# A change to a kernel

A Trainium2 kernel in Tile. Each change is traced through the code before it is run; then its result is given, and at the end why.

## The inputs

From the reference program:

~~~python
D_MODEL = 1024
BATCH = 1
SEQ = 1024
DEPTH = 1
DEC_BATCH = 1
DEC_SEQ = 64
PAST_LEN = 512
CHUNK = 64
N_META = 16
HEAD_DIM = 64
D_ATT = D_MODEL // 2
D_CONV = D_MODEL - D_ATT
N_HEADS = D_ATT // HEAD_DIM
N_KV = 2
GROUP = N_HEADS // N_KV
KV_DIM = N_KV * HEAD_DIM
WINDOW = 128
BAND_CHUNKS = -(-WINDOW // CHUNK) + 1
CONV_W = 31
RMS_EPS = 1e-6
LN_EPS = 1e-5
ATTN_SCALE = HEAD_DIM ** -0.5
SPLIT_IDX = [D_ATT, D_ATT + KV_DIM, D_ATT + 2 * KV_DIM, 2 * D_ATT + 2 * KV_DIM,
             2 * D_ATT + 2 * KV_DIM + 2 * D_CONV]
D_IN = 2 * D_ATT + 2 * KV_DIM + 3 * D_CONV
kernel_name = "hymba_swa_sink_conformer_conv_stream_step"
_drawn_inputs = setup_inputs
def setup_inputs(seed: int = 0) -> dict:
    key = jax.random.key(seed)
    ks = jax.random.split(key, 18)
    rows = min(WINDOW, PAST_LEN)
    f32 = jnp.float32
    nrm = lambda k, shp: jax.random.normal(k, shp, f32)
    return {
        "x_prompt": nrm(ks[0], (BATCH, SEQ, D_MODEL)),
        "x_sample": nrm(ks[1], (DEC_BATCH, DEC_SEQ, D_MODEL)),
        "cache_k": nrm(ks[2], (DEPTH, DEC_BATCH, rows, N_KV, HEAD_DIM)),
        "cache_v": nrm(ks[3], (DEPTH, DEC_BATCH, rows, N_KV, HEAD_DIM)),
        "state_conv": 0.5 * nrm(ks[4], (DEPTH, DEC_BATCH, CONV_W - 1, D_CONV)),
        "meta_tokens": nrm(ks[5], (N_META, D_MODEL)),
        "g_pre": 1.0 + 0.05 * nrm(ks[6], (DEPTH, D_MODEL)),
        "w_in": nrm(ks[7], (DEPTH, D_MODEL, D_IN)) * D_MODEL ** -0.5,
        "sinks": 0.5 * nrm(ks[8], (DEPTH, N_HEADS)),
        "g_att": 1.0 + 0.05 * nrm(ks[9], (DEPTH, D_ATT)),
        "conv_w": nrm(ks[10], (DEPTH, CONV_W, D_CONV)) * CONV_W ** -0.5,
        "ln_g": 1.0 + 0.05 * nrm(ks[11], (DEPTH, D_CONV)),
        "ln_b": 0.02 * nrm(ks[12], (DEPTH, D_CONV)),
        "w_pw": nrm(ks[13], (DEPTH, D_CONV, D_CONV)) * D_CONV ** -0.5,
        "g_conv": 1.0 + 0.05 * nrm(ks[14], (DEPTH, D_CONV)),
        "w_out": nrm(ks[15], (DEPTH, D_ATT + D_CONV, D_MODEL)) * (D_ATT + D_CONV) ** -0.5,
        "g_post": 1.0 + 0.05 * nrm(ks[16], (DEPTH, D_MODEL)),
    }
def setup_inputs(seed=0):
    import zlib
    import numpy as np
    out = dict(_drawn_inputs(seed))
    spreads = {}
    factors = {'sinks': 8.0, 'ln_b': 5.586}
    for name, (base, spread) in spreads.items():
        noise = np.random.default_rng([zlib.crc32(name.encode()), seed]).standard_normal(out[name].shape)
        drawn = base * np.exp(spread * noise) if base else spread * noise
        out[name] = __import__('jax').numpy.asarray(drawn.astype(out[name].dtype))
    for name, factor in factors.items():
        out[name] = (out[name] * factor).astype(out[name].dtype)
    return out
~~~

## The kernel

This version passes the check below.

~~~python
from contextlib import ExitStack, contextmanager
import numpy as np
import concourse.bass as bass
import concourse.tile as tile
from concourse import mybir
from concourse.masks import make_identity
from concourse._compat import with_exitstack
F32 = mybir.dt.float32
F32R = mybir.dt.float32r
AF = mybir.ActivationFunctionType
ALU = mybir.AluOpType
P = 128
D = 1024
SEQ = 1024
DEC = 64
META = 16
NTOK = SEQ + DEC + META
NQ = SEQ + DEC
KT = D // P
HD = 64
NH = 8
W = 31
LEFT = W - 1
UW = LEFT + SEQ + LEFT + DEC
HW = UW - LEFT
SOFF = SEQ + LEFT
CH = ((0, 384), (384, 768), (768, NTOK))
LNC = ((0, 280), (280, 560), (560, 840), (840, HW))
LNR = ((0, 384), (384, 768), (768, HW))
NCHUNK = SEQ // HD
MB = META + 2
PB = MB + 2 * HD
NKEY = 3 * HD + MB
RMS_EPS = 1e-6
LN_EPS = 1e-5
QT, AT, BT, GAT, GBT = 0, 4, 8, 12, 16
KM, VM = 20, 21
PW = 22
WORDER = [AT, BT, AT + 1, BT + 1, KM, AT + 2, BT + 2, VM, AT + 3, BT + 3] + [
    QT, QT + 1, QT + 2, QT + 3, GBT, GBT + 1, GBT + 2, GAT, GBT + 3, GAT + 1, GAT + 2, GAT + 3, PW, PW + 1]
@with_exitstack
def layer_kernel(ctx: ExitStack, tc: tile.TileContext, x, x_fm, w_in, w_pw, w_out, vec, g_post,
                 bias_in, cache_kT, cache_k, cache_v, stateT,
                 y_p, y_s, nk_p, nv_p, nc_p, nk_s, nv_s, nc_s):
    nc = tc.nc
    @contextmanager
    def prio(p):
        old = tc.cur_priority
        tc.cur_priority = p
        yield
        tc.cur_priority = old
    keep = tc.keep_in_program_order
    pinned = [True]
    class Engine:
        def __init__(self, engine):
            self.engine = engine
        def __getattr__(self, name):
            op = getattr(self.engine, name)
            def call(*a, **k):
                ins = op(*a, **k)
                return keep(ins) if pinned[0] else ins
            return call
    act, dve, pool = Engine(nc.scalar), Engine(nc.vector), Engine(nc.gpsimd)
    def mm(*a, **k):
        return tc.keep_in_program_order(nc.tensor.matmul(*a, **k))
    def tp(*a, **k):
        return tc.keep_in_program_order(nc.tensor.transpose(*a, **k))
    const = ctx.enter_context(tc.tile_pool(name="const", bufs=1))
    bigp = ctx.enter_context(tc.tile_pool(name="bigp", bufs=1))
    wp = ctx.enter_context(tc.tile_pool(name="wp", bufs=2))
    m4 = ctx.enter_context(tc.tile_pool(name="m4", bufs=2))
    sm = ctx.enter_context(tc.tile_pool(name="sm", bufs=2))
    psum = ctx.enter_context(tc.tile_pool(name="psum", bufs=1, space=bass.MemoryType.PSUM))
    def ps_tile(tag, bufs, name):
        return psum.tile([P, 512], F32, tag=tag, bufs=bufs, name=name)
    def chunks(ap):
        return ap.rearrange("p (c q) -> p c q", q=HD)
    def mm_ps(name):
        return ps_tile("mm", 3, name)
    def qtile(name, shape, dt=F32):
        return sm.tile(list(shape), dt, tag="qb", bufs=1, name=name)
    def any_ps(i, name):
        return ps_tile(*(("mm", 3), ("s", 2), ("pt", 2))[i % 3], name)
    def slot(tag, name, shape=(P, 1152), dt=F32):
        return m4.tile(list(shape), dt, tag=tag, bufs=4 if tag == "B" else 2, name=name)
    URG = -100000
    ident = const.tile([P, P], F32, name="ident")
    make_identity(nc, ident)
    ones_m = const.tile([P, P], F32, name="ones_m")
    dve.memset(ones_m, 1.0 / 512.0)
    small = const.tile([P, 21], F32, name="small")
    ra, rc = small[:, 0:9], small[:, 9:18]
    mhalf, zero, warm = (small[:, 18 + i:19 + i] for i in range(3))
    dve.memset(mhalf, -0.5)
    dve.memset(zero, 0.0)
    act.activation(warm, mhalf, AF.Sigmoid)
    vt = const.tile([P, 28 + 4 * W], F32, name="vec_t")
    bias = const.tile([P, 2, 4, NKEY], F32, name="bias")
    vE = const.tile([P, P], F32, name="vE")
    vO = const.tile([P, P], F32, name="vO")
    vtok = sm.tile([P, 9, P], F32, tag="vT", bufs=1, name="vtok")
    H = const.tile([P, 4, HW], F32, name="H")
    g_pre = vt[:, 0:8]
    g_ac = vt[:, 8:16]
    ln_g = vt[:, 16:20]
    ln_b = vt[:, 20:24]
    snk = vt[:, 24:28]
    def conv_w(i, j):
        return vt[:, 28 + i * W + j:29 + i * W + j]
    raws = {}
    halves = {}
    pre = {}
    def load_raw(p, parts=((0, KT),)):
        if p < len(WORDER) and (p not in raws or parts[0][0]):
            m = WORDER[p]
            src = w_in[m] if m < PW else w_pw[m - PW]
            if not parts[0][0]:
                raws[p] = wp.tile([P, KT, P], F32, tag="wraw", bufs=2, name=f"wraw{m}") if p != 2 else None
            for a, b in parts:
                if p == 2:
                    dst = halves[a] = sm.tile([P, 4, P], F32, tag="asq", bufs=2, name=f"wraw{m}_{a}")
                else:
                    dst = raws[p][:, a:b]
                nc.sync.dma_start(dst, src[:, a * P:b * P].rearrange("p (k c) -> p k c", c=P))
    def split_w(p, on_dve=False, dst=None, a=0, b=KT):
        m = WORDER[p]
        load_raw(p)
        if not a:
            pre[m] = dst or (wp.tile([P, KT, P], F32R, tag="whi", name=f"whi{m}"),
                             wp.tile([P, KT, P], F32R, tag="wlo", name=f"wlo{m}"))
        hi, lo = pre[m]
        raw, hi, lo = halves[a] if p == 2 else raws[p][:, a:b], hi[:, a:b], lo[:, a:b]
        if on_dve:
            dve.tensor_copy(hi, raw)
        else:
            act.activation(hi, raw, AF.Copy)
        pool.tensor_tensor(out=lo, in0=raw, in1=hi.bitcast(F32), op=ALU.subtract)
    def ahead(mi, n):
        p = WORDER.index(mi)
        if n == 0:
            load_raw(p + 2)
        if n == (0 if AT <= mi < BT else 2 if BT <= mi < GAT else 1):
            split_w(p + 1)
    KG = ((0, 3), (3, 6), (6, KT))
    xT = []
    xg = {}
    rbc = {}
    hoff = ((0, 0), (1344, 1344), (0, 384))
    rx = {}
    diag = {}
    xk = sm.tile([P, 1008], F32, tag="kT", bufs=1, name="xk")
    xs = sm.tile([P, 672], F32, tag="sq", bufs=1, name="xs")
    Hflat = H.rearrange("p a b -> p (a b)")
    def width(n):
        return CH[n][1] - CH[n][0]
    def load_x(n, g):
        w = width(n)
        a, b = KG[g]
        if g == 0:
            xT.append(bigp.tile([P, KT, 2, w], F32R, tag=f"big{n}", name=f"xT{n}"))
        t = slot(("T", "P", "B")[g], f"x{n}_{g}") if n < 2 else (xk, vtok.rearrange("p t c -> p (t c)"), xs)[g]
        xg[n, g] = t[:, :(b - a) * w].rearrange("p (k t) -> p k t", t=w)
        o = KT * CH[n][0]
        keep(nc.sync.dma_start(xg[n, g], x_fm[:, o + a * w:o + b * w].rearrange("p (k t) -> p k t", t=w)))
    def split_x(n, k):
        hi_x(n, k)
        lo_x(n, k)
    def hi_x(n, k):
        src = xg[n, k // 3][:, k % 3]
        hi = xT[n][:, k, 0, :]
        act.activation(hi, src, AF.Copy, scale=g_pre[:, k:k + 1])
    def lo_x(n, k):
        src = xg[n, k // 3][:, k % 3]
        hi, lo = xT[n][:, k, 0, :], xT[n][:, k, 1, :]
        dve.scalar_tensor_tensor(out=lo, in0=src, scalar=g_pre[:, k:k + 1], in1=hi.bitcast(F32),
                                 op0=ALU.mult, op1=ALU.subtract)
    def rstd_of(dst, ss, r, n):
        dve.tensor_scalar(out=ss[:r, 0:1], in0=ss[:r, 0:1], scalar1=1.0 / n, scalar2=RMS_EPS,
                                op0=ALU.mult, op1=ALU.add)
        pool.tensor_tensor(out=dst[:r], in0=ss[:r, 0:1], in1=mhalf[:r], op=ALU.pow)
    def sq_of(n, k):
        w = width(n)
        o = hoff[n][k // 4] + k * w
        return Hflat[:, o:o + w]
    def square_x(n, g):
        w = width(n)
        a, b = KG[g]
        for k0, k1 in ((a, b),) if n < 2 or g != 1 else ((a, a + 1), (a + 1, b)):
            o = hoff[n][k0 // 4]
            act.activation(Hflat[:, o + k0 * w:o + k1 * w],
                           xg[n, g][:, k0 - a:k1 - a].rearrange("p k t -> p (k t)"), AF.Square)
    def pair_x():
        pool.tensor_tensor(out=sq_of(0, 6), in0=sq_of(0, 6), in1=sq_of(0, 7), op=ALU.add)
    def sum_x(n):
        w = width(n)
        for h in (4, 2, 1):
            o = hoff[n][h // 4] + h * w
            pool.tensor_tensor(out=Hflat[:, :h * w], in0=Hflat[:, :h * w], in1=Hflat[:, o:o + h * w], op=ALU.add)
    def renorm(g):
        a, b = KG[g]
        xf = xg[0, g]
        for k in range(a, b):
            act.activation(xf[:, k - a], xf[:, k - a], AF.Copy, scale=g_pre[:, k:k + 1])
        pool.tensor_tensor(out=xf, in0=xf, in1=rbc[0].unsqueeze(1).broadcast_to([P, b - a, 384]), op=ALU.mult)
    def resplit(g):
        a, b = KG[g]
        xf = xg[0, g]
        hi, lo = xT[0][:, a:b, 0, :], xT[0][:, a:b, 1, :]
        act.activation(hi, xf, AF.Copy)
        pool.tensor_tensor(out=lo, in0=xf, in1=hi.bitcast(F32), op=ALU.subtract)
    def add_x(n, g):
        a, b = KG[g]
        if n == 0:
            b = min(b, 7)
        for k in range(max(a, 1), b):
            dve.tensor_tensor(out=sq_of(n, 0), in0=sq_of(n, 0), in1=sq_of(n, k), op=ALU.add)
    def x_tiles(n):
        w = width(n)
        return [(j, o, min(P, w - o)) for j, o in enumerate(range(0, w, P))]
    def stat_x(n):
        ps = ps_tile("pt", 2, f"xs{n}")
        r = rx[n] = sm.tile([P, 4], F32, tag="rln", bufs=2, name=f"rx{n}")
        dve.memset(r, 1.0)
        for j, o, w in x_tiles(n):
            mm(ps[:w, 2 * j:2 * j + 2], lhsT=sq_of(n, 0)[:, o:o + w], rhs=ones_m[:, 0:2], start=True, stop=True)
        for j, o, w in x_tiles(n):
            dve.tensor_scalar(out=r[:w, j:j + 1], in0=ps[:w, 2 * j:2 * j + 1], scalar1=512.0 / D,
                              scalar2=RMS_EPS, op0=ALU.mult, op1=ALU.add)
        pool.tensor_tensor(out=r[:, :3], in0=r[:, :3], in1=mhalf.broadcast_to([P, 3]), op=ALU.pow)
    def diag_x(n):
        r = rx[n]
        diag[n] = sm.tile([P, 384], F32, tag="gate", bufs=7, name=f"xd{n}")
        for j, o, w in x_tiles(n):
            dve.tensor_scalar(out=diag[n][:, o:o + w], in0=ident[:, :w], scalar1=r[:, j:j + 1],
                              scalar2=512.0, op0=ALU.mult, op1=ALU.mult)
    def bcast_x(n):
        w = width(n)
        ps = ps_tile("pt", 2, f"xr{n}")
        mm(ps[:, :w], lhsT=ones_m, rhs=diag[n][:, :w], start=True, stop=True)
        rbc[n] = ps[:, :w]
        if n == 0:
            rbc[n] = sm.tile([P, 384], F32, tag="gate", bufs=7, name="rbc")
            act.activation(rbc[n], ps[:, :w], AF.Copy)
    def scale_x(n, g):
        a, b = KG[g]
        dve.tensor_tensor(out=xg[n, g], in0=xg[n, g],
                          in1=rbc[n].unsqueeze(1).broadcast_to([P, b - a, width(n)]), op=ALU.mult)
    KS = [(k, s) for k in range(KT) for s in range(3)]
    SK = [(k, s) for k in range(KT) for s in range(2)] + [(k, 2) for k in range(KT)]
    HK = [(k, s) for k in range(KT) for s in (0, 2, 1)]
    def unit(mi, n, done, seq=None, ps=None):
        c0, c1 = CH[n]
        if mi not in (KM, VM) and not (AT <= mi < GAT):
            c1 = min(c1, NQ)
        wd = c1 - c0
        box = []
        first = seq is not None
        seq = seq or (KS if n else SK)
        def step(k, s):
            def go():
                if not box:
                    box.append(ps_tile(ps, 2, f"g{mi}_{n}") if ps else mm_ps(f"g{mi}_{n}"))
                    if not first:
                        ahead(mi, n)
                hi, lo = pre[mi]
                lw, part = ((hi, 0), (hi, 1), (lo, 0))[s]
                mm(box[0][:, :wd], lhsT=lw[:, k, :], rhs=xT[n][:, k, part, :wd],
                   start=((k, s) == seq[0]), stop=((k, s) == seq[-1]))
                if (k, s) == seq[-1]:
                    with prio(URG):
                        done(box[0], n, c0, c1)
            return go
        return [step(k, s) for k, s in seq]
    queue = []
    taps = []
    pace = [8.6, 0]
    def tick():
        if taps:
            pace[1] += 1
            if pace[1] >= pace[0]:
                pace[1] -= pace[0]
                f, j = taps.pop(0)
                f(j)
    def fill(k):
        for _ in range(min(k, len(queue))):
            queue.pop(0)()
            tick()
    def drain():
        fill(len(queue))
    def ucols(c0, c1):
        out = []
        for a, b, off in ((0, SEQ, LEFT), (SEQ, NQ, 2 * LEFT), (NQ, NTOK, LEFT - NTOK)):
            s, e = max(c0, a), min(c1, b)
            if s < e:
                out.append((s, e, s + off))
        return out
    us = {}
    late = []
    def ab_units(i, seqs=(None,) * 3, ps=None):
        out = []
        pas = {}
        def start():
            us[i] = u = slot("B", f"u{i}")
            dve.memset(u[:, 0:LEFT - META], 0.0)
            nc.sync.dma_start(u[:, LEFT + SEQ:LEFT + SEQ + LEFT], stateT[:, i, :])
        def done_a(ps, n, c0, c1):
            if n == 0:
                start()
            pas[n] = ps
        def done_b(pb, n, c0, c1):
            if n or i > 1:
                sg = new_sg(n)
                act.activation(sg[:, :c1 - c0], pb[:, :c1 - c0], AF.Sigmoid)
                glu(sg, n, c0, c1)
                return
            box = []
            def first():
                sg = new_sg(n)
                box.append(sg)
                dve.tensor_tensor(out=sg, in0=pb[:, :384], in1=rbc[0], op=ALU.mult)
                act.activation(sg, sg, AF.Sigmoid)
            def second():
                dve.tensor_tensor(out=box[0], in0=box[0], in1=rbc[0], op=ALU.mult)
                glu(box[0], n, c0, c1)
            late.extend((first, second))
        def new_sg(n):
            return sm.tile([P, 384], F32, tag="gate", bufs=7, name=f"sg{i}_{n}")
        def glu(sg, n, c0, c1):
            u = us[i]
            for s, e, o in ucols(c0, c1):
                dve.tensor_tensor(out=u[:, o:o + e - s], in0=pas[n][:, s - c0:e - c0],
                                        in1=sg[:, s - c0:e - c0], op=ALU.mult)
            if n == 2:
                conv(i)
        for n in range(3):
            out.append((unit(AT + i, n, done_a, seqs[n], None if n else ps),
                        unit(BT + i, n, done_b, seqs[n], None if n else ps)))
        return out
    def conv_outs(i):
        u = us[i]
        ps = ps_tile("pt", 2, f"uo{i}")
        tp(ps[:LEFT, 0:P], u[:, SEQ:SEQ + LEFT], ident)
        tp(ps[:LEFT, P:2 * P], u[:, UW - LEFT:UW], ident)
        so = sm.tile([P, 2 * P], F32, tag="gate", bufs=7, name=f"uso{i}")
        act.activation(so[:LEFT], ps[:LEFT, :2 * P], AF.Copy)
        nc.sync.dma_start(nc_p[:, i * P:(i + 1) * P], so[:LEFT, 0:P])
        nc.sync.dma_start(nc_s[:, i * P:(i + 1) * P], so[:LEFT, P:2 * P])
    def conv(i):
        u = us[i]
        h = H[:, i, :]
        def tap(j):
            if j == 0:
                keep(dve.tensor_scalar(out=h, in0=u[:, 0:HW], scalar1=conv_w(i, 0), scalar2=None,
                                             op0=ALU.mult))
            else:
                keep(dve.scalar_tensor_tensor(out=h, in0=u[:, j:j + HW], scalar=conv_w(i, j), in1=h,
                                                    op0=ALU.mult, op1=ALU.add))
        taps.extend([(tap, j) for j in range(W)])
    def gtile(name):
        return sm.tile([P, 384], F32, tag="gate", bufs=7, name=name)
    rln = {}
    def ln_pre(n):
        a, b = LNR[n]
        hc = H[:, :, a:b]
        t = sqc[:, a:b]
        dve.tensor_tensor(out=t, in0=hc[:, 0], in1=hc[:, 1], op=ALU.add)
        dve.tensor_tensor(out=t, in0=t, in1=hc[:, 2], op=ALU.add)
        dve.tensor_tensor(out=t, in0=t, in1=hc[:, 3], op=ALU.add)
    def ln_mean(n):
        a, b = LNR[n]
        w = b - a
        hc = H[:, :, a:b]
        mu = mm_ps(f"mu{n}")
        mm(mu[:, :w], lhsT=ones_m, rhs=sqc[:, a:b], start=True, stop=True)
        dve.tensor_tensor(out=hc, in0=hc, in1=mu[:, :w].unsqueeze(1).broadcast_to([P, 4, w]),
                                op=ALU.subtract)
        v = sqc[:, a:b]
        act.activation(v, hc[:, 0], AF.Square)
        for i in range(1, 4):
            q = gtile(f"vq{n}_{i}")[:, :w]
            act.activation(q, hc[:, i], AF.Square)
            pool.tensor_tensor(out=v, in0=v, in1=q, op=ALU.add)
    def ln_tiles(n):
        a, b = LNR[n]
        return [(j, o, min(P, b - a - o)) for j, o in enumerate(range(0, b - a, P))]
    def ln_var(n):
        a, b = LNR[n]
        ps = mm_ps(f"var{n}")
        r = rln[n] = sm.tile([P, 4], F32, tag="rln", bufs=2, name=f"rln{n}")
        dve.memset(r, 1.0)
        for j, o, w in ln_tiles(n):
            mm(ps[:w, 2 * j:2 * j + 2], lhsT=sqc[:, a + o:a + o + w], rhs=ones_m[:, 0:2], start=True, stop=True)
        for j, o, w in ln_tiles(n):
            dve.tensor_scalar(out=r[:w, j:j + 1], in0=ps[:w, 2 * j:2 * j + 1], scalar1=LN_EPS,
                                    scalar2=None, op0=ALU.add)
        nt = len(ln_tiles(n))
        pool.tensor_tensor(out=r[:, :nt], in0=r[:, :nt], in1=mhalf.broadcast_to([P, nt]), op=ALU.pow)
    def ln_diag(n):
        a, b = LNR[n]
        d = sqc[:, a:b]
        for j, o, wt in ln_tiles(n):
            dve.tensor_scalar(out=d[:, o:o + wt], in0=ident[:, :wt], scalar1=rln[n][:, j:j + 1],
                                    scalar2=512.0, op0=ALU.mult, op1=ALU.mult)
    def ln_scale(n):
        a, b = LNR[n]
        w = b - a
        hc = H[:, :, a:b]
        ps = mm_ps(f"rstd{n}")
        mm(ps[:, :w], lhsT=ones_m, rhs=sqc[:, a:b], start=True, stop=True)
        dve.tensor_tensor(out=hc, in0=hc, in1=ps[:, :w].unsqueeze(1).broadcast_to([P, 4, w]),
                                op=ALU.mult)
    def silu(n):
        a, b = LNC[n]
        for i in range(4):
            act.activation(H[:, i, a:b], H[:, i, a:b], AF.Silu, scale=ln_g[:, i:i + 1], bias=ln_b[:, i:i + 1])
    def split_z(n):
        a, b = LNC[n]
        w = b - a
        hc = H[:, :, a:b]
        zh = slot("T", f"zh{n}", (P, 4, 280), F32R)
        zl = slot("P", f"zl{n}", (P, 4, 280), F32R)
        dve.tensor_copy(zh[:, :, :w], hc)
        dve.tensor_tensor(out=zl[:, :, :w], in0=hc, in1=zh[:, :, :w].bitcast(F32), op=ALU.subtract)
        zs[n] = zh, zl
    def pointwise(n, m, wpw):
        a, b = LNC[n]
        w = b - a
        zh, zl = zs[n]
        hi, lo = wpw[m // 2]
        off = 4 * (m % 2)
        ps = any_ps(4 * n + m, f"pw{n}_{m}")
        for s, (lw, z) in enumerate(((hi, zh), (lo, zh), (hi, zl))):
            for k in range(4):
                mm(ps[:, :w], lhsT=lw[:, off + k, :], rhs=z[:, k, :w],
                   start=(k == 0 and s == 0), stop=(k == 3 and s == 2))
        with prio(URG):
            dve.tensor_tensor(out=H[:, m, a:b], in0=ps[:, :w], in1=gbs[m][:, a:b], op=ALU.mult)
            if m == 0:
                act.activation(sqc[:, a:b], ps[:, :w], AF.Square)
            else:
                t = sm.tile([P, 384], F32, tag="gate", bufs=7, name=f"csq{n}_{m}")
                act.activation(t[:, :w], ps[:, :w], AF.Square)
                pool.tensor_tensor(out=sqc[:, a:b], in0=sqc[:, a:b], in1=t[:, :w], op=ALU.add)
    def row_rstd(src, r, dst, name, ps):
        for o in range(0, P, r):
            mm(ps[o:o + r, 0:2], lhsT=src, rhs=ones_m[:, 0:2], start=True, stop=True)
        r = P
        t = sm.tile([P, 1], F32, tag="rr", bufs=2, name=name + "t")
        dve.tensor_scalar(out=t[:r], in0=ps[:r, 0:1], scalar1=RMS_EPS, scalar2=None,
                                op0=ALU.add)
        pool.tensor_tensor(out=dst[:r], in0=t[:r], in1=mhalf[:r], op=ALU.pow)
    asq = {}
    att = {}
    kqs = {}
    def split_keys():
        kx = sm.tile([P, 2, 4 * PB + NKEY], F32R, tag="sq", bufs=1, name="kx")
        ky = sm.tile([P, 2, 2 * HD + 4 * PB], F32R, tag="kT", bufs=1, name="ky")
        meta = kTb[:, NQ:NTOK]
        half = 4 * 2 * HD
        def pairs(t, a, lo, hi):
            return t[:, a:a + 4 * PB].rearrange("p (b w) -> p b w", w=PB)[:, :, lo:hi]
        for t, o, a, more in ((kx, 0, 0, ((4 * PB, kc), (4 * PB + 2 * HD, meta), (4 * PB + 2 * HD + MB, kTb[:, SEQ:NQ]))),
                              (ky, half, 2 * HD, ((0, kTb[:, half - 2 * HD:half]),))):
            hi, lo = t[:, 0], t[:, 1]
            todo = [(kTb[:, o:o + half].rearrange("p (b w) -> p b w", w=2 * HD),
                     *(pairs(u, a, MB, PB) for u in (hi, lo))),
                    (meta.unsqueeze(1).broadcast_to([P, 4, META]), *(pairs(u, a, 0, META) for u in (hi, lo)))]
            todo += [(src, *(u[:, c:c + src.shape[1]] for u in (hi, lo))) for c, src in more]
            for src, h, l in todo:
                act.activation(h, src, AF.Copy)
                dve.tensor_tensor(out=l, in0=src, in1=h.bitcast(F32), op=ALU.subtract)
            for u in (hi, lo):
                pool.tensor_copy(pairs(u, a, META, MB), zero.unsqueeze(1).broadcast_to([P, 4, 2]))
                if t is kx:
                    c = 4 * PB + 2 * HD + META
                    pool.tensor_copy(u[:, c:c + 2], zero.broadcast_to([P, 2]))
        return kx, ky
    def window(c):
        if c == NCHUNK:
            return kxy[0], 4 * PB, 0
        if c < 2:
            return kxy[0], 0, HD * (2 - c)
        o = PB * ((c - 2) // 2) + HD * (c % 2)
        return (kxy[0], o + MB, 0) if c < 8 else (kxy[1], o - 3 * PB, 0)
    def att_prep(c):
        qs = kqs[c] = sm.tile([P, 2, 4, HD], F32R, tag="qs", bufs=2, name=f"qs{c}")
        act.activation(qs[:, 0], qb[:, c], AF.Copy)
        dve.tensor_tensor(out=qs[:, 1], in0=qb[:, c], in1=qs[:, 0].bitcast(F32), op=ALU.subtract)
    def att_scores(c):
        kt, k0, lo = window(c)
        qs = kqs.pop(c)
        sps = [ps_tile("s", 2, f"s{c}_{g}") for g in range(2)]
        for j in range(2):
            for n, (kp, qp) in enumerate(((0, 0), (0, 1), (1, 0))):
                for g in range(2):
                    gs = slice(g * HD, (g + 1) * HD)
                    mm(sps[g][:, j * 256 + lo:j * 256 + NKEY],
                       lhsT=qs[gs, qp, 2 * j:2 * j + 2, :].rearrange("p t q -> p (t q)"),
                       rhs=kt[gs, kp, k0:k0 + NKEY - lo], start=n == 0, stop=n == 2)
        T = slot("T", f"T{c}", (P, 4, NKEY))
        st = sm.tile([P, 12], F32, tag="st", bufs=2, name=f"st{c}")
        att[c] = lo, T
        for j in range(2):
            for g in range(2):
                i = 2 * g + j
                keep(dve.tensor_tensor_reduce(
                    out=T[:, i, lo:], in0=sps[g][:, j * 256 + lo:j * 256 + NKEY],
                    in1=bias[:, c % 2, i, lo:], scale=-0.125, scalar=3.0e38, op0=ALU.add, op1=ALU.min,
                    accum_out=st[:, i:i + 1]))
        def exps():
            for i in (0, 2, 1, 3):
                act.activation(T[:, i, lo:], T[:, i, lo:], AF.Exp, scale=-1.0,
                               bias=st[:, i:i + 1], accum_out=st[:, 4 + i:5 + i])
        def norm():
            keep(dve.reciprocal(st[:, 8:12], st[:, 4:8]))
            for i in range(4):
                keep(dve.tensor_scalar(out=T[:, i, lo:], in0=T[:, i, lo:],
                                             scalar1=st[:, 8 + i:9 + i], scalar2=None, op0=ALU.mult))
        return exps, norm
    avs = {}
    def att_v(c):
        if c % 2 == 0:
            nc.sync.dma_start(vE[MB:MB + HD], vtok[:HD, c // 2])
            avs[c] = [(NKEY, vE)]
            if c:
                avs[c].insert(0, (2 * HD, vcache if c == NCHUNK else vtok[:, c // 2 - 1]))
        else:
            if c > 1:
                nc.sync.dma_start(vO[:HD], vtok[HD:, c // 2 - 1])
            avs[c] = [(HD + MB, vO if c > 1 else vE), (NKEY, vtok[:, c // 2])]
    def att_transpose(c):
        lo, T = att[c]
        pt = slot("P", f"PT{c}", (P, 2, 512))
        att[c] = []
        for n, (end, v) in enumerate(avs.pop(c)):
            k = end - lo
            ps = ps_tile("pt", 2, f"p{'ab'[n]}{c}")
            for i in range(4):
                tp(ps[:k, i * P:(i + 1) * P], T[:, i, lo:end], ident)
            if n == 0 or c == NCHUNK or c < 8:
                act.activation(pt[:k, n, :], ps[:k, :], AF.Copy)
            else:
                dve.tensor_copy(pt[:k, n, :], ps[:k, :])
            att[c].append((k, v, pt[:, n]))
            lo = end
    def att_values(c):
        sample = c == NCHUNK
        av = ps_tile("av", 1, f"av{c}")
        last = len(att[c]) - 1
        for n, (k, v, pt) in enumerate(att[c]):
            for g in range(2):
                mm(av[g * HD:(g + 1) * HD, :256], lhsT=v[:k, g * HD:(g + 1) * HD],
                   rhs=pt[:k, g * 256:(g + 1) * 256], start=n == 0, stop=n == last)
        av4 = av[:, :256].rearrange("p (t q) -> p t q", t=4)
        act.activation(qb[:, c], av4, AF.Copy)
        Tt = c // 2
        if Tt not in asq:
            asq[Tt] = sm.tile([P, 4, P], F32, tag="asq", bufs=2, name=f"asq{Tt}")
        o = (c % 2) * HD
        act.activation(asq[Tt][:, :, o:o + HD], qb[:, c], AF.Square)
        if c % 2 or sample:
            w = HD if sample else P
            s = asq[Tt]
            pool.tensor_tensor(out=s[:, 0:2, :w], in0=s[:, 0:2, :w], in1=s[:, 2:4, :w], op=ALU.add)
            pool.tensor_tensor(out=s[:, 0, :w], in0=s[:, 0, :w], in1=s[:, 1, :w], op=ALU.add)
    def att_stats(Tt):
        w = HD if Tt == 8 else P
        row_rstd(asq[Tt][:, 0, :w], w, ra[:, Tt:Tt + 1], f"ra{Tt}", mm_ps(f"ra{Tt}"))
    warm_ps = ps_tile("av", 1, "warm_ps")
    for _ in range(11):
        mm(warm_ps[:, :P], lhsT=ident, rhs=ident, start=True, stop=True)
    keep(nc.sync.dma_start(vt, vec))
    h1, h2 = (0, 4), (4, KT)
    load_x(0, 0)
    load_raw(0, [h1])
    load_raw(1, [h1])
    load_x(0, 1)
    load_raw(0, [h2])
    load_raw(1, [h2])
    load_x(0, 2)
    wq = qtile("wq", (P, 4, KT, P), F32R)
    split_x(0, 0)
    split_w(0, b=4)
    split_x(0, 1)
    split_w(1, True, b=4)
    split_x(0, 2)
    (a0, b0), (a1, b1) = ([list(u) for u in zip(*ab_units(i, (SK, KS, KS) if i else (SK, HK, HK), (None, "s")[i]))]
                          for i in range(2))
    def run(*units, at={}):
        for i, fs in enumerate(zip(*units)):
            for f in at.get(i, ()):
                f()
            for f in fs:
                f()
                tick()
    def call(f, *a, **k):
        return lambda: f(*a, **k)
    def by(u, m):
        return [lambda fs=u[i:i + m]: [f() for f in fs] for i in range(0, len(u), m)]
    S, N, L, H_, L_ = split_x, scale_x, call, hi_x, lo_x
    run(by(a0[0][:2 * KT], 2), by(b0[0][:2 * KT], 2), at={
        0: [L(square_x, 0, 0)],
        1: [L(add_x, 0, 0), L(S, 0, 3), L(S, 0, 4)],
        2: [L(split_w, 0, a=4), L(S, 0, 5), L(split_w, 1, True, a=4)],
        4: [L(S, 0, 6), L(S, 0, 7), L(square_x, 0, 1)],
        5: [L(square_x, 0, 2), L(load_raw, 2, [h1, h2]), L(load_x, 1, 0),
            L(load_x, 1, 1), L(load_x, 1, 2), L(load_raw, 3, [h1, h2]), L(add_x, 0, 1)],
        6: [L(pair_x)],
        7: [L(split_w, 2, dst=(wq[:, 0], wq[:, 1]), b=4), L(add_x, 0, 2)]})
    run(a0[0][2 * KT:])
    for g in range(3):
        load_x(2, g)
    run(b0[0][2 * KT:], at={
        3: [L(stat_x, 0)], 4: [L(split_w, 2, a=4), L(square_x, 1, 0), L(add_x, 1, 0)], 6: [L(square_x, 1, 1)]})
    run(a1[0], at={
        2: [L(square_x, 1, 2), L(diag_x, 0)],
        3: [L(add_x, 1, 1)],
        8: [L(bcast_x, 0), L(add_x, 1, 2), L(split_w, 3, dst=(wq[:, 2], wq[:, 3]), b=4)] + [L(square_x, 2, g) for g in range(3)],
        21: [L(stat_x, 1), late.pop(0), L(split_w, 3, a=4)],
        22: [L(diag_x, 1), late.pop(0)]})
    load_raw(4)
    load_raw(5)
    run(b1[0], at={
        0: [L(sum_x, 2)],
        8: [L(bcast_x, 1), L(N, 1, 0), L(H_, 1, 0), L(H_, 1, 1), L(N, 1, 1), L(L_, 1, 0), L(L_, 1, 1)],
        16: [L(S, 1, 2)]})
    run(by(a0[1], 3), by(b0[1], 3), at={
        0: [L(S, 1, 3), L(H_, 1, 4), L(H_, 1, 5), L(N, 1, 2), L(L_, 1, 4), L(L_, 1, 5)],
        1: [L(H_, 1, 6), L(H_, 1, 7)], 3: [L(stat_x, 2), L(L_, 1, 6), L(L_, 1, 7)], 4: [L(diag_x, 2)],
        5: [L(bcast_x, 2), L(N, 2, 0), L(S, 2, 0), L(S, 2, 1), L(N, 2, 1)]})
    run(by(a0[2], 3), by(b0[2], 3), at={
        0: [L(S, 2, 2), L(S, 2, 3)], 1: [L(S, 2, 4), L(S, 2, 5), L(renorm, 0)],
        2: [L(N, 2, 2), L(S, 2, 6), L(S, 2, 7)], 5: late, 7: [L(resplit, 0), L(renorm, 1)]})
    run(a1[1], at={4: [L(split_w, 4)], 12: [L(resplit, 1), L(renorm, 2)]})
    run(b1[1])
    run(a1[2], at={8: [L(resplit, 2)]})
    run(b1[2])
    qb = qtile("qb", (P, NCHUNK + 1, 4, HD))
    keep(nc.sync.dma_start(bias, bias_in))
    for i, o in enumerate((2 * HD, HD)):
        dve.tensor_scalar(out=bias[:, i, :, o + META:o + META + 1], in0=snk.unsqueeze(2), scalar1=8.0,
                                scalar2=None, op0=ALU.mult)
    pool.memset(vE, 0.0)
    pool.memset(vO, 0.0)
    kc = sm.tile([P, P], F32, tag="asq", bufs=2, name="kc")
    keep(nc.sync.dma_start(kc, cache_kT))
    vcache = sm.tile([P, P], F32, tag="gate", bufs=7, name="vcache")
    keep(nc.sync.dma_start(vcache, cache_v))
    keep(nc.sync.dma_start(nk_s[0:64], cache_k[64:128]))
    keep(nc.sync.dma_start(nv_s[0:64], cache_v[64:128]))
    def add_ab(i):
        pace[0] = 8.9
        for ua, ub in ab_units(i):
            queue.extend(ua + ub)
    def add_kv(mi, dst):
        pace[0] = 8.8
        for n in range(3):
            queue.extend(unit(mi, n, lambda ps, n, c0, c1: act.activation(
                dst[:, c0:c1], ps[:, :c1 - c0], AF.Copy)))
    def add_q(t):
        for n in range(3):
            queue.extend(unit(QT + t, n, lambda ps, n, c0, c1: act.activation(
                qb[:, c0 // HD:c1 // HD, t, :], chunks(ps[:, :c1 - c0]), AF.Copy)))
    gbs = {}
    def add_gb(t):
        def done(ps, n, c0, c1):
            if n == 0:
                gbs[t] = slot("B", f"gb{t}")
                pool.memset(gbs[t][:, SEQ:SOFF], 0.0)
            for s, e, o in ((c0, min(c1, SEQ), c0), (max(c0, SEQ), c1, SOFF)):
                if s < e:
                    act.activation(gbs[t][:, o:o + e - s], ps[:, s - c0:e - c0], AF.Copy)
        for n in range(3):
            queue.extend(unit(GBT + t, n, done))
    gas = []
    dve.tensor_scalar(out=g_ac[:, 0:4], in0=g_ac[:, 0:4], scalar1=0.5, scalar2=None, op0=ALU.mult)
    def gate_att(ready):
        for g in [g for g in gas if all(c in ready for c in range(g[2] // HD, g[3] // HD))]:
            gas.remove(g)
            t, n, c0, c1, gt = g
            dst = qb[:, c0 // HD:c1 // HD, t, :]
            pool.tensor_tensor(out=dst, in0=dst, in1=chunks(gt[:, :c1 - c0]), op=ALU.mult)
    def add_ga(t):
        def done(ps, n, c0, c1):
            gt = sm.tile([P, 384], F32, tag="gate", bufs=7, name=f"ga{t}_{n}")
            gt = gt[:, :c1 - c0]
            act.activation(gt, ps[:, :c1 - c0], AF.Tanh, scale=0.5)
            dve.scalar_tensor_tensor(out=gt, in0=gt, scalar=1.0, in1=ps[:, :c1 - c0], op0=ALU.add, op1=ALU.mult)
            gas.append((t, n, c0, c1, gt))
        for n in range(3):
            queue.extend(unit(GAT + t, n, done))
    kTb = slot("P", "kTb")
    add_kv(KM, kTb)
    fill(24)
    conv_outs(0)
    fill(36)
    conv_outs(1)
    drain()
    add_ab(2)
    drain()
    vfm = slot("T", "vfm")
    add_kv(VM, vfm)
    fill(60)
    conv_outs(2)
    drain()
    add_ab(3)
    fill(24)
    kxy = split_keys()
    for g in range(3):
        ps = ps_tile("pt", 2, f"vt{g}")
        for j in range(3):
            T = 3 * g + j
            r = P if T < 8 else NTOK - 8 * P
            tp(ps[:r, j * P:(j + 1) * P], vfm[:, T * P:T * P + r], ident)
        m = 3 if g < 2 else 2
        act.activation(vtok[:, 3 * g:3 * g + m], ps[:, :m * P].rearrange("p (t c) -> p t c", c=P), AF.Copy)
        if g == 2:
            act.activation(vtok[:r, 8], ps[:r, 2 * P:3 * P], AF.Copy)
    act.activation(vE[:META], vtok[HD:HD + META, 8], AF.Copy)
    act.activation(vO[HD:HD + META], vtok[HD:HD + META, 8], AF.Copy)
    ops_ = ps_tile("pt", 2, "ops")
    tp(ops_[:, 0:P], kTb[:, SEQ - P:SEQ], ident)
    tp(ops_[:HD, P:2 * P], kTb[:, SEQ:NQ], ident)
    so = slot("P", "kvo", (P, 2 * P))
    act.activation(so[:, 0:P], ops_[:, 0:P], AF.Copy)
    act.activation(so[:HD, P:], ops_[:HD, P:2 * P], AF.Copy)
    nc.sync.dma_start(nk_p, so[:, 0:P])
    nc.sync.dma_start(nk_s[64:128], so[:HD, P:])
    nc.sync.dma_start(nv_p, vtok[:, 7])
    nc.sync.dma_start(nv_s[64:128], vtok[:HD, 8])
    drain()
    pace[0] = 8.8
    for t in range(4):
        add_q(t)
    fill(60)
    conv_outs(3)
    drain()
    for add, t in ((add_gb, 0), (add_gb, 1), (add_gb, 2), (add_ga, 0), (add_gb, 3), (add_ga, 1),
                   (add_ga, 2), (add_ga, 3)):
        add(t)
    order = [NCHUNK] + list(range(NCHUNK))
    pace[0] = 12
    fill(8)
    att_prep(order[0])
    att_v(order[0])
    fill(16)
    L0, GATE, REST = 11, (12,14,16), 72
    for i in range(max(len(order) + 1, L0 + 7)):
        left = len(order) + 1 - i
        quota = (max(24, -(-(len(queue) - REST) // left)) if i else 48) if left > 0 else 26
        n = i - L0
        if i == 2:
            pace[0] = 7.5
        if i < len(order):
            exps, norm = att_scores(order[i])
        if i + 1 < len(order):
            att_prep(order[i + 1])
        fill((32 if i == 1 else 4) if left > 0 else 0)
        if 0 < i <= len(order):
            att_transpose(order[i - 1])
        if i < len(order):
            exps()
        if i in GATE:
            gate_att(order[:i - 1])
        fill(8 if left > 0 else 4)
        if n == 0:
            while taps:
                f, j = taps.pop(0)
                f(j)
            sqc = sm.tile([P, HW], F32, tag="sq", bufs=1, name="sqc")
        for step, at in ((ln_pre, (0,1,3)), (ln_diag, (2, 4, 6))):
            if n in at:
                step(at.index(n))
        if i < len(order):
            norm()
        fill(8 if left > 0 else 4)
        if 0 < i <= len(order):
            att_values(order[i - 1])
        if 0 < i < len(order):
            att_v(order[i])
        if i == len(order):
            split_w(len(WORDER) - 1, on_dve=True, dst=[sm.tile([P, KT, P], F32R, tag=t, bufs=1, name=f"w1{t}")
                                          for t in ("kT", "vT")])
        if 3 <= i < len(order) + 3:
            c = order[i - 3]
            if c % 2 or c == NCHUNK:
                att_stats(c // 2)
        for step, d in ((ln_mean, 0), (ln_var, 1), (ln_scale, 2)):
            if n - d in (0, 2, 4):
                fill(2)
                step((n - d) // 2)
        fill((quota - 20 if left > 0 else 8) - (2 if 0 <= n <= 6 else 0))
    def gb_silu(i):
        act.activation(gbs[i][:, :HW], gbs[i][:, :HW], AF.Silu)
    WO = [4, 5, 6, 7, 0, 1, 2, 3]
    wo = {}
    wos = {}
    wraws = {}
    def wo_parts(i):
        if 3 * (i // 3) == i:
            n = min(3, KT - i)
            wo[i] = bigp.tile([P, n, 2, D], F32R, tag=f"big{i // 3}", name=f"wo{i}")
        k = WO[i]
        t = wo[3 * (i // 3)]
        wos[k] = (t[:, i % 3, 0, :], t[:, i % 3, 1, :])
    def wo_load(i):
        m = 2 if i in (2, 5) else 1
        wraws[i] = [wp.tile([P, D], F32, tag="wraw", bufs=2, name=f"woraw{i}") if m == 1 else
                    sm.tile([P, D // 2], F32, tag="qs", bufs=2, name=f"woraw{i}_{h}") for h in range(m)]
        for h, raw in enumerate(wraws[i]):
            nc.sync.dma_start(raw, w_out[WO[i], :, h * D // m:(h + 1) * D // m])
    def wo_hi(i):
        k = WO[i]
        wo_parts(i)
        m = len(wraws[i])
        for h, raw in enumerate(wraws[i]):
            hi = wos[k][0][:, h * D // m:(h + 1) * D // m]
            act.activation(hi, raw, AF.Copy, scale=g_ac[:, k:k + 1])
    def wo_lo(i):
        k = WO[i]
        m = len(wraws[i])
        for h, raw in enumerate(wraws[i]):
            hi, lo = (t[:, h * D // m:(h + 1) * D // m] for t in wos[k])
            dve.scalar_tensor_tensor(out=lo, in0=raw, scalar=g_ac[:, k:k + 1],
                                     in1=hi.bitcast(F32), op0=ALU.mult, op1=ALU.subtract)
        if i + 3 < KT:
            wo_load(i + 3)
    def merge_views(T):
        r = P if T < 8 else HD
        h0 = T * P if T < 8 else SOFF
        mh, ml = mrg[T]
        for half in range(2):
            d = mh[:, 4 * half:4 * half + 4, :r]
            dl = ml[:, 4 * half:4 * half + 4, :r]
            if half:
                src = H[:, :, h0:h0 + r]
            else:
                src = qb[:, 2 * T:2 * T + r // HD].rearrange("p c t q -> p t c q")
                d = d.rearrange("p t (c q) -> p t c q", q=HD)
                dl = dl.rearrange("p t (c q) -> p t c q", q=HD)
            yield src, d, dl
    def merge_hi(T):
        mh = wp.tile([P, KT, P], F32R, tag="whi", name=f"mh{T}")
        ml = wp.tile([P, KT, P], F32R, tag="wlo", name=f"ml{T}") if T < 8 else mh[:, :, HD:]
        mrg[T] = mh, ml
        for src, d, dl in merge_views(T):
            act.activation(d, src, AF.Copy)
    def merge_lo(T):
        for src, d, dl in merge_views(T):
            dve.tensor_tensor(out=dl, in0=src, in1=d.bitcast(F32), op=ALU.subtract)
    rcs = set()
    def rc_rstd(T):
        if T in rcs:
            return
        rcs.add(T)
        r = P if T < 8 else HD
        h0 = T * P if T < 8 else SOFF
        row_rstd(sqc[:, h0:h0 + r], r, rc[:, T:T + 1], f"rc{T}", ps_tile("av", 1, f"rc{T}"))
    zs = {}
    mrg = {}
    R0 = (12, 24, 24)
    for i, m in enumerate(R0):
        if i > 1:
            gate_att(order)
        if i < 2:
            silu(i)
            split_z(i)
        else:
            gb_silu(2 * i - 4)
            gb_silu(2 * i - 3)
        fill(m)
    for i in range(2 * len(R0) - 4, 4):
        gb_silu(i)
    gate_att(order)
    drain()
    gate_att(order)
    for i in range(3):
        wo_load(i)
    plan = "h0 h1,l0 l1,S2,z2 . h2 l2,S3 h3 h4,z3,M0,l3,h5 . . r0,n0 l4,l5 h6,h7 l6 l7 r1,M1,n1".split()
    tasks = dict(h=wo_hi, l=wo_lo, S=silu, z=split_z, M=merge_hi, n=merge_lo, r=rc_rstd)
    for n in range(4):
        for m in range(4):
            pointwise(n, m, [pre[PW], pre[PW + 1]])
            for c in plan[4 * n + m].split(","):
                if c != ".":
                    tasks[c[0]](int(c[1]))
    att_stats(7)
    pinned[0] = False
    gp = slot("B", "gpost", (P, D))
    nc.sync.dma_start(gp, g_post.broadcast_to([P, D]))
    def parts(T, mh, ml, half):
        steps = ((P, ml, 0), (P, mh, 1), (P, mh, 0)) if T < 8 else ((HD, mh, 1), (P, mh, 0))
        out = [(k, m, lw, wos[k][i]) for k in range(4 * half, 4 * half + 4) for m, lw, i in steps]
        out.insert(0, out.pop(len(steps) - 1))
        return [u + (i == 0, i == len(out) - 1) for i, u in enumerate(out)]
    ny = 0
    for T in (0, 1, 8, 2, 3, 4, 5, 6, 7):
        t0 = T * P
        r = P if T < 8 else HD
        if T not in mrg:
            merge_hi(T)
            merge_lo(T)
        mh, ml = mrg[T]
        xi = slot("T", f"xr{T}", (P, D))
        nc.sync.dma_start(xi[:r], x[t0:t0 + r])
        y = slot("B", f"y{T}", (P, D))
        junk = sm.tile([P, 512], F32, tag="asq", bufs=2, name=f"yj{T}")
        ss = sm.tile([P, 6], F32, tag="yss", bufs=3, name=f"yss{T}")
        cuts = [0, 512, 1024] if T < 7 or T == 8 else [0, 512, 768, 1024]
        for j, (j0, j1) in enumerate(zip(cuts, cuts[1:])):
            js = slice(j0, j1)
            for half in (1, 0):
                ps = any_ps(ny := ny + 1, f"y{T}_{j}_{half}")[:, :j1 - j0]
                for k, m, lw, rh, st, sp in parts(T, mh, ml, half):
                    mm(ps[:m], lhsT=lw[:, k, :m], rhs=rh[:, js], start=st, stop=sp)
                if T == 0 and j < 2 and half == 1:
                    rc_rstd(8 * j)
                if j == 1 and half == 0 and T < 7:
                    rc_rstd(T + 1)
                with prio(URG):
                    if half == 1:
                        act.activation(y[:, js], ps, AF.Copy, scale=rc[:, T:T + 1])
                    else:
                        dve.scalar_tensor_tensor(out=y[:, js], in0=ps, scalar=ra[:, T:T + 1],
                                                       in1=y[:, js], op0=ALU.mult, op1=ALU.add)
            if T == 8:
                act.activation(junk[:r], y[r:P, js], AF.Copy)
                dve.tensor_tensor(out=y[:r, js], in0=y[:r, js], in1=junk[:r], op=ALU.add)
            act.activation(junk[:r, :j1 - j0], y[:r, js], AF.Square, accum_out=ss[:r, j:j + 1])
            if j:
                dve.tensor_tensor(out=ss[:r, 0:1], in0=ss[:r, 0:1], in1=ss[:r, j:j + 1], op=ALU.add)
            pinned[0] = T == 7 and j1 == D
            if j1 == D:
                rstd_of(ss[:, 5:6], ss, r, D)
            dve.tensor_tensor(out=y[:r, js], in0=y[:r, js], in1=gp[:r, js], op=ALU.mult)
            pinned[0] = False
        o = slot("P", f"o{T}", (P, D))
        dst = y_p[t0:t0 + r] if T < 8 else y_s
        for j in range(1 if T < 7 else 2):
            js = slice(0, D) if T < 7 else slice(512 * j, 512 * j + 512)
            dve.scalar_tensor_tensor(out=o[:r, js], in0=y[:r, js], scalar=ss[:r, 5:6], in1=xi[:r, js],
                                           op0=ALU.mult, op1=ALU.add)
            nc.sync.dma_start(dst[:, js], o[:r, js])
_OUTS = [(1024, 1024), (64, 1024), (128, 128), (128, 128), (30, 512),
         (128, 128), (128, 128), (30, 512)]
_SHAPES = [(1, 1024, 1024), (1, 64, 1024), (1, 1, 128, 2, 64), (1, 1, 128, 2, 64),
           (1, 1, 30, 512), (1, 1, 128, 2, 64), (1, 1, 128, 2, 64), (1, 1, 30, 512)]
def _head_cols(base):
    return [np.r_[base + 64 * t:base + 64 * t + 64, base + 64 * (t + 4):base + 64 * (t + 4) + 64]
            for t in range(4)]
def _plain_cols(base, n):
    return [np.arange(base + 128 * i, base + 128 * (i + 1)) for i in range(n)]
def _layout(inputs):
    f = {k: np.asarray(v) for k, v in inputs.items()}
    x = np.concatenate([f["x_prompt"][0], f["x_sample"][0], f["meta_tokens"]], axis=0)
    w = f["w_in"][0].reshape(8, 128, -1)
    cols = (_head_cols(0) + _plain_cols(1280, 4) + _plain_cols(1792, 4) + _head_cols(768)
            + _plain_cols(2304, 4) + _plain_cols(512, 2))
    w_in = np.stack([w[:, :, c].transpose(1, 0, 2).reshape(128, 1024) for c in cols])
    hrow = np.concatenate(_head_cols(0))
    orow = np.concatenate([hrow, np.arange(512, 1024)])
    w_out = f["w_out"][0][orow].reshape(8, 128, 1024)
    pw = f["w_pw"][0].reshape(4, 128, 2, 2, 128)
    w_pw = pw.transpose(2, 1, 3, 0, 4).reshape(2, 128, 1024)
    fm = lambda a: a.reshape(-1, 128).T
    sinks = f["sinks"][0].reshape(4, 2)
    vec = np.concatenate([
        fm(f["g_pre"][0]), fm(f["g_att"][0][hrow]), fm(f["g_conv"][0]), fm(f["ln_g"][0]),
        fm(f["ln_b"][0]), np.repeat(sinks.T, 64, axis=0),
        f["conv_w"][0].reshape(31, 4, 128).transpose(2, 1, 0).reshape(128, 124)], axis=1)
    bias = np.zeros((2, 64, 2, 4, NKEY), np.float32)
    dist = np.abs(np.arange(64)[:, None] + 128 - np.arange(192)[None, :]).astype(np.float32)
    for v, m in enumerate((128, 64)):
        keys = np.r_[0:m, m + MB:NKEY]
        bias[:, :, v, :, m + MB - 1] = -1e30
        for i in range(4):
            for h2 in range(2):
                bias[h2, :, v, i, keys] = (-8.0 * 2.0 ** -(2 * i + h2 + 1) * dist).T
    st = f["state_conv"][0, 0].reshape(30, 4, 128).transpose(2, 1, 0)
    ck = f["cache_k"][0, 0].reshape(128, 128)
    cv = f["cache_v"][0, 0].reshape(128, 128)
    xk = x.T.reshape(KT, P, NTOK).transpose(1, 0, 2)
    x_fm = np.concatenate([xk[:, :, a:b].reshape(P, -1) for a, b in CH], axis=1)
    return [x, x_fm, w_in, w_pw, w_out, vec, f["g_post"].reshape(1, 1024),
            bias.reshape(128, 2, 4, NKEY), ck.T, ck, cv, st]
_IN_NAMES = ["x", "x_fm", "w_in", "w_pw", "w_out", "vec", "g_post", "bias", "cache_kT", "cache_k",
             "cache_v", "stateT"]
def kernel(**inputs):
    import concourse.bacc as _bacc
    from concourse.bass_utils import run_bass_kernel_spmd as _run
    nc = _bacc.Bacc("TRN2", target_bir_lowering=False, num_devices=1)
    arrays, args = {}, []
    for name, a in zip(_IN_NAMES, _layout(inputs)):
        a = np.ascontiguousarray(a)
        arrays[f"in_{name}_dram"] = a
        args.append(nc.dram_tensor(f"in_{name}_dram", a.shape, mybir.dt.from_np(a.dtype),
                                   kind="ExternalInput").ap())
    for i, shape in enumerate(_OUTS):
        args.append(nc.dram_tensor(f"out_{i}_dram", shape, F32, kind="ExternalOutput").ap())
    with tile.TileContext(nc) as tc:
        layer_kernel(tc, *args)
    r = _run(nc, [arrays], core_ids=[0])
    return tuple(np.asarray(r.results[0][f"out_{i}_dram"]).reshape(s) for i, s in enumerate(_SHAPES))
~~~

## The check

Each version is built for the chip and then run in the instruction-level simulator with its race detector on. The run must end, and the outputs must be finite and agree with the reference within bounds. A version can fail by a data race, a semaphore race, a deadlock, NaN or inf, wrong values, a read of memory that it has not written, or a refusal by the build. The simulator fills memory that was never written with NaN and refuses most reads of bytes that still belong to an earlier tile. Tile gives a tile its slot at its first write; tiles of one tag take their slots in the order in which the code first writes them, while other ready work may be reordered; a deadlock over slots is found when the kernel is built.

## Change 1, to the kernel above

~~~diff
--- before.py
+++ after.py
@@ -134,7 +134,7 @@
             dve.tensor_copy(hi, raw)
         else:
             act.activation(hi, raw, AF.Copy)
-        pool.tensor_tensor(out=lo, in0=raw, in1=hi.bitcast(F32), op=ALU.subtract)
+        dve.tensor_tensor(out=lo, in0=raw, in1=hi.bitcast(F32), op=ALU.subtract)
     def ahead(mi, n):
         p = WORDER.index(mi)
         if n == 0:
@@ -273,7 +273,7 @@
         return [step(k, s) for k, s in seq]
     queue = []
     taps = []
-    pace = [8.6, 0]
+    pace = [9.6, 0]
     def tick():
         if taps:
             pace[1] += 1
@@ -296,7 +296,7 @@
         return out
     us = {}
     late = []
-    def ab_units(i, seqs=(None,) * 3, ps=None):
+    def ab_units(i, seqs=(None,) * 3):
         out = []
         pas = {}
         def start():
@@ -333,8 +333,7 @@
             if n == 2:
                 conv(i)
         for n in range(3):
-            out.append((unit(AT + i, n, done_a, seqs[n], None if n else ps),
-                        unit(BT + i, n, done_b, seqs[n], None if n else ps)))
+            out.append((unit(AT + i, n, done_a, seqs[n]), unit(BT + i, n, done_b, seqs[n], "s")))
         return out
     def conv_outs(i):
         u = us[i]
@@ -584,7 +583,7 @@
     split_x(0, 1)
     split_w(1, True, b=4)
     split_x(0, 2)
-    (a0, b0), (a1, b1) = ([list(u) for u in zip(*ab_units(i, (SK, KS, KS) if i else (SK, HK, HK), (None, "s")[i]))]
+    (a0, b0), (a1, b1) = ([list(u) for u in zip(*ab_units(i, (SK, KS, KS) if i else (SK, HK, HK)))]
                           for i in range(2))
     def run(*units, at={}):
         for i, fs in enumerate(zip(*units)):
@@ -649,11 +648,11 @@
     keep(nc.sync.dma_start(nk_s[0:64], cache_k[64:128]))
     keep(nc.sync.dma_start(nv_s[0:64], cache_v[64:128]))
     def add_ab(i):
-        pace[0] = 8.9
+        pace[0] = 9.8
         for ua, ub in ab_units(i):
             queue.extend(ua + ub)
     def add_kv(mi, dst):
-        pace[0] = 8.8
+        pace[0] = 9.8
         for n in range(3):
             queue.extend(unit(mi, n, lambda ps, n, c0, c1: act.activation(
                 dst[:, c0:c1], ps[:, :c1 - c0], AF.Copy)))
@@ -729,7 +728,7 @@
     nc.sync.dma_start(nv_p, vtok[:, 7])
     nc.sync.dma_start(nv_s[64:128], vtok[:HD, 8])
     drain()
-    pace[0] = 8.8
+    pace[0] = 9.8
     for t in range(4):
         add_q(t)
     fill(60)
@@ -739,7 +738,7 @@
                    (add_ga, 2), (add_ga, 3)):
         add(t)
     order = [NCHUNK] + list(range(NCHUNK))
-    pace[0] = 12
+    pace[0] = 10
     fill(8)
     att_prep(order[0])
     att_v(order[0])
~~~

### Trace

1. Hunks in diff order.
- `split_w`: the `lo` subtraction moves from `pool` to `dve`. It touches `wlo`, `wraw`, `asq` halves, `wq` and, for the last weight, tags `kT`/`vT`.
- `pace` starts at 9.6 instead of 8.6, so conv taps are emitted more slowly.
- `ab_units` loses `ps`; every B unit takes PSUM tag `"s"` (2 banks), every A unit `"mm"` (3).
- The caller drops `(None, "s")[i]`.
- `add_ab` pace 8.9 to 9.8; `add_kv` 8.8 to 9.8; before the Q units 8.8 to 9.8; before attention 12 to 10.

2. Operands of the moved subtraction. `dve.tensor_tensor(out=lo, in0=raw, in1=hi.bitcast(F32), ...)` has two SBUF fp32 inputs, both starting at partition 0, with an F32R output, the form `split_keys` already issues. `hi` is written one line earlier by ACT or DVE. This closes legally.

3. Can DVE now wait on PE in a ring? The `lo` write needs a `wlo` slot, which PE releases after the weight two back. `split_w(4)` comes at step 4 of `run(a1[1], ...)`; slot 0 held AT, last read by `a0[2]`, already earlier in PE order. The last split uses `vT`, whose final reader is `att_values(order[i - 1])`, emitted just above it. `load_raw(5)` needs raw 3, and both halves of `split_w(3)` are emitted before it. This closes.

4. PSUM tags. A0 n=0 goes to mm and B0 n=0 to s; both are held until `late` runs at 21 and 22 of `a1[0]`. A1 n=0 (mm) and B1 n=0 (s) are held until `5: late`. Meanwhile B0 n=1 has the other s bank, and B0 n=2 follows once the sigmoid has read n=1, or once `first` has read B1. The DVE work ahead of `late` in that run does not need B0 n=2's matmuls. A1 holds one mm bank, leaving two for A0 n=1 and n=2. Units for i = 2, 3 finish before `att_scores` takes `"s"`. This closes; no name `ps` is left unbound, since `done_a` has its own parameter.

5. Does the pace matter to correctness? Tag `"B"` has 4 slots. First writes: `x0_2, x1_2, u0, u1, u2, u3, gb0, gb1, gb2, gb3`. At gb3, the tiles gb0 to gb2 are live (read later in `pointwise`), so gb3 can only have u3's slot. u3 is released after the 124th tap (4 × 31). The first write of gb3 is `pool.memset(gbs[t][:, SEQ:SOFF], 0.0)`, followed by ACT copies.

6. When is gb3 written? The queue is gb0, gb1, gb2, ga0, gb3, with 72 steps each and 24 per n. Its n=0 `done` runs in pop 4·72 + 24 = 312, after 311 ticks of this queue.

7. Taps before that queue. `conv(0)` arms them in the last B group of `a0[2]/b0[2]`: 1 tick, then 96 for `a1[1], b1[1], a1[2], b1[2]`, so 97. At 9.6 that is 10 taps, remainder 1.0. KM 72, ab2 144, VM 72, ab3 144, Q 288 make 720 ticks at 9.8: 721.0 / 9.8 gives 73 taps, remainder 5.6. The total is 83. `taps` never runs empty: conv(2) arrives with about 32 of 62 done and conv(3) with about 54 of 93.

8. Taps within that queue. `fill(8)` and `fill(16)` give 24; i=0 gives 48; i=1 gives 32 + 8 + 8 + 6 = 54 (quota 26). That is 126 ticks at pace 10: 131.6 gives 13 taps, remainder 1.6, total 96. From i=2 the pace is 7.5; the 185 remaining ticks give 186.6 / 7.5 = 24. The total at gb3's `done` is 120, four short of 124.

9. Check of the method on the passing constants: 97 ticks at 8.6 give 11; KM 8; ab2 16; VM 8; ab3 16; Q 33; sum 92. Then 11 at pace 12 and 24 at 7.5 make 127, which exceeds 124. There u3's taps were all emitted before gb3. The change removes that margin.

10. gb2 needs u2's 93 taps at pop 168: after 126 ticks there are 96 already, so it closes. gb0 and gb1 need 31 and 62, and 83 were done. Only gb3 is in question.

11. Does emission after the write merely delay? Each iteration from i=2 to i=9 takes 24 pops, so i=9 covers pops 295 to 318, and pop 312 falls in its third fill, after `norm()`. Pool's memset and ACT's gb3 copies wait for u3. Both wrappers are pinned through `keep(ins) if pinned[0]`, and `pinned` is still true here. Tap 121 is emitted at tick 312; the next ones come at about ticks 320, 327 and 335, all inside i=10's fills.

12. What DVE meets before them. Iteration i=10 begins with `att_scores(order[10])`, whose `qs` was prepared in i=9 before the block. Then comes `att_prep(order[11])`: `act.activation(qs[:, 0], qb[:, c], AF.Copy)` sits behind gb3's copy in ACT order, and `dve.tensor_tensor(out=qs[:, 1], ..., in1=qs[:, 0].bitcast(F32), ...)` needs it. This DVE instruction precedes taps 122 to 124, whose fills follow it. The taps are kept in program order too.

13. The ring: DVE's `qs` lo waits for ACT's `qs` hi; that waits for ACT's gb3 copy; that waits for the u3 slot; that waits for taps 122 to 124, behind the `qs` lo on DVE. Can another slot serve gb3? No: the other three hold gb0, gb1 and gb2. Can reordering help? No, since every link is pinned. `while taps:` at n == 0 comes only at i=11, too late.

14. Weighing: the engine move and the PSUM retagging close. The slower tap pace leaves u3 alive when gb3 needs its slot, a cycle that no schedule avoids, so the forecast is a deadlock over slots found when the kernel is built.

Verdict before the run: it deadlocks (chance of passing: 4 in 100).

### Result

The version deadlocked.

~~~text
DeadlockException: Deadlock detected!
Tile wraw15_2802 (needed by I-2803, InstDMACopy from kernel.py::124) is waiting for a slot of tag 'wraw' of pool 'wp' (bufs=2); all of that tag's slots are held by wraw13_2263, wraw14_2536.
Tile gb3_2619 (needed by I-2620, InstMemset from kernel.py::60) is waiting for a slot of tag 'B' of pool 'm4' (bufs=4); all of that tag's slots are held by gb0_1712, gb1_1862, gb2_2080, u3_1097.
Tile g19_2_2716 (needed by I-2717, InstMatmult from kernel.py::65) is waiting for a slot of tag 'mm' of pool 'psum' (bufs=3); all of that tag's slots are held by g19_0_2535, g19_1_2623, ra2_2640.
If the tiles on a line above must be live at the same time, raise bufs= for their tag or give some of them another tag.
  line 999, in kernel: with tile.TileContext(nc) as tc:
~~~

## Trying a fix

Steps 8 and 13 found this fault: gb3_2619 waits for a "B" slot while gb0_1712, gb1_1862, gb2_2080 and u3_1097 hold all four. The repair must emit tap 124 before pop 312; shortening the 7.5 pace keeps every pace that the change set.

~~~diff
--- before.py
+++ after.py
@@ -750,5 +750,5 @@
         n = i - L0
         if i == 2:
-            pace[0] = 7.5
+            pace[0] = 6
         if i < len(order):
             exps, norm = att_scores(order[i])
~~~

After 126 ticks 96 taps are out with remainder 1.6. At pace 6 the other 28 need 167 ticks, so tap 124 falls at tick 293, inside i=8, ahead of pop 312 in i=9. The u3 slot then depends on earlier instructions only. DVE order shifts, but each tap still has its inputs, and no space is added. A deadlock later in the code, hidden so far, is the remaining risk; it looks small. Chance of passing: 88 in 100.

The patched version passed the check.

The run confirms that re-pacing the taps alone cures the fault: the slot shortage is gone and no other fault showed; the patched version was not run on a chip. The patch keeps the moved subtraction and the retagging, but gives up part of the wider tap spacing: from i=2 the pace is 6, where 7.5 was there before the change. The patched run does not test which DVE instruction closed the ring first. The "must" of the try is stricter than the rule: the message also offers more slots or another tag, which was not tried.

## Why change 1 failed

The message gives the slot shortage, and the rule follows from it and the pinned order: a tile's first write waits for a slot, and no pinned instruction ahead of the release may wait for that write. With these four slots, tap 124 must therefore come before pop 312, or nothing ahead of it on DVE may depend on the `gb3` writes or on what follows them on Pool or ACT.

A link nearer than step 13's stands in the code. Pop 313 calls `split_w`: its ACT `hi` follows the `gb3` copy, and `dve.tensor_tensor(out=lo, ...)`, moved to DVE by this change, needs that `hi`. Taps 122 to 124 come behind it in pinned order. The message names no pair of waiting instructions, but it shows `ra2` still held. The DVE read of `ra2` is emitted in i=9, after pop 313 and before the `qs` subtraction of i=10, so DVE had already stopped at this link.

Before the change, 127 taps by the count put all 124 ahead of the write, and Pool did the subtraction.

On a chip. The build stops while the instructions are being ordered, so no program exists and nothing reaches a chip.

The trace in hindsight. The forecast of the trace was right. Steps 5 to 8 decided it; 83, 96 and 120 recount.

Step 3 asked only whether DVE waits on PE and ended "This closes"; step 14 repeated "The engine move and the PSUM retagging close". For the engine move that holds where tap 124 comes ahead of the `gb3` write, as in the patched version. At the paces of change 1 it is false: the moved subtraction at pop 313 waits on ACT behind `gb3`, ahead of taps 122 to 124.

Steps 12 and 13 gave the `qs` subtraction of i=10 as the link. It would also block, but it comes later; step 12 missed the subtraction at pop 313.

The patched version bears out the count: with the subtraction still on DVE, emitting the taps sooner was enough.

To carry over. When interleaved work is re-paced, recount which tap is emitted before the first write that needs the tapped tile's slot. When an instruction moves to a pinned queue, check whether its producer stands behind that write and whether the releasing reads stand behind the moved instruction.
